# A change to a kernel

A Trainium2 kernel in raw Bass. Each change is traced through the code before it is run; then its result is given, and at the end why.

## The inputs

From the reference program:

~~~python
D_MODEL = 2048
BATCH = 1
SEQ = 256
DEPTH = 2
HEAD_DIM = 128
A_WIDTH = D_MODEL // 2
A_GROUPS = A_WIDTH // 128
CHUNK = 128
B_HEADS = (D_MODEL // 2) // HEAD_DIM
B_WIDTH = B_HEADS * HEAD_DIM
DILATED_PAIRS = ((128, 1), (512, 4), (2048, 16))
ATT_BLOCK = 128
C_HEADS = D_MODEL // HEAD_DIM
C_WIDTH = C_HEADS * HEAD_DIM
D_FF = 4 * D_MODEL
N_EVEN = (DEPTH + 1) // 2
N_ODD = DEPTH // 2
RMS_EPS = 1e-6
LN_EPS = 1e-5
kernel_name = "hybrid_gmlp_dilated_stickbreak_trunk"
_drawn_inputs = setup_inputs
def setup_inputs(seed: int = 0) -> dict:
    key = jax.random.key(seed)
    ks = jax.random.split(key, 16)
    f32 = jnp.float32
    def nrm(k, shape, scale):
        return jax.random.normal(k, shape, f32) * scale
    def gain(k, shape):
        return 1.0 + 0.02 * jax.random.normal(k, shape, f32)
    return {
        "x": jax.random.normal(ks[0], (BATCH, SEQ, D_MODEL), f32),
        "norm_pre_mix": gain(ks[1], (DEPTH, D_MODEL)),
        "norm_post_mix": gain(ks[2], (DEPTH, D_MODEL)),
        "norm_pre_ffn": gain(ks[3], (DEPTH, D_MODEL)),
        "norm_post_ffn": gain(ks[4], (DEPTH, D_MODEL)),
        "ab_w_in": nrm(ks[5], (N_EVEN, D_MODEL, 2 * A_WIDTH + 3 * B_WIDTH), D_MODEL ** -0.5),
        "sgu_ln_g": gain(ks[6], (N_EVEN, A_WIDTH)),
        "sgu_ln_b": nrm(ks[7], (N_EVEN, A_WIDTH), 0.02),
        "sgu_w": nrm(ks[8], (N_EVEN, A_GROUPS, CHUNK, CHUNK), CHUNK ** -0.5),
        "sgu_b": 1.0 + nrm(ks[9], (N_EVEN, A_GROUPS, CHUNK), 0.1),
        "ab_w_out": nrm(ks[10], (N_EVEN, A_WIDTH + B_WIDTH, D_MODEL), (A_WIDTH + B_WIDTH) ** -0.5),
        "sb_w_in": nrm(ks[11], (N_ODD, D_MODEL, 3 * C_WIDTH), D_MODEL ** -0.5),
        "sb_w_out": nrm(ks[12], (N_ODD, C_WIDTH, D_MODEL), C_WIDTH ** -0.5),
        "ffn_w1": nrm(ks[13], (DEPTH, D_MODEL, D_FF), D_MODEL ** -0.5),
        "ffn_w2": nrm(ks[14], (DEPTH, D_FF, D_MODEL), D_FF ** -0.5),
    }
def setup_inputs(seed=0):
    import zlib
    import numpy as np
    out = dict(_drawn_inputs(seed))
    spreads = {}
    factors = {'norm_post_mix': 2.941,
     'norm_pre_ffn': 3.245,
     'norm_post_ffn': 10.363,
     'sgu_ln_g': 6.931,
     'sgu_ln_b': 7.124}
    for name, (base, spread) in spreads.items():
        noise = np.random.default_rng([zlib.crc32(name.encode()), seed]).standard_normal(out[name].shape)
        drawn = base * np.exp(spread * noise) if base else spread * noise
        out[name] = __import__('jax').numpy.asarray(drawn.astype(out[name].dtype))
    for name, factor in factors.items():
        out[name] = (out[name] * factor).astype(out[name].dtype)
    return out
~~~

## The kernel

This version passes the check below. Parts that the changes do not touch are left out, as marked.

~~~python
from contextlib import ExitStack
import numpy as np
import concourse.bass as bass
from concourse import mybir
F32 = mybir.dt.float32
F32R = mybir.dt.float32r
ALU = mybir.AluOpType
ACT = mybir.ActivationFunctionType
AX = mybir.AxisListType
P = 128
T = 256
TB = T // P
D = 2048
KT = D // P
NC = 512
TICKS = KT // 2
QUARTERS = 4
RING = 4
A_W = D // 2
GROUPS = A_W // P
LAYERS = 2
POWERS_TO_X = (1, 5, 8, 11)
X_BANK = (6, 7, 4, 5, 2, 3, 6, 7)
DFF = 4 * D
FGROUPS = DFF // D
HG = 4
L0_HEADS = 8
L1_GROUPS = 4
SCALE = float(P) ** -0.5
RMS_EPS = 1e-6
LN_EPS = 1e-5
TRI = 3 * P
FAR = 1e30
ROW_HALVES = [(b, slice(h * D // 2, (h + 1) * D // 2)) for b in range(TB) for h in range(2)]
X_PARTS = 4
U_IN0, U_OUT0, U_FFN0, U_IN1, U_OUT1, U_FFN1, UNITS = 0, 10, 14, 46, 58, 62, 94
OUT_ORDER = ([(u, s) for u in range(3) for s in range(6)] + [(u, s) for u in range(3) for s in (6, 7)]
             + [(3, s) for s in range(8)])
OUT_BUF = [0, 1, 2, 0]
OUT_POST = {20: 0, 22: 1, 24: 2}
GATE, GATE_HI, GATE_LO = (5, 7, 10, 12), (6, 9, 11, 13), (6, 9, 11, 13)
MIX = (1, 2, 8, 9)
TURNS_GATE = {9: 3, 11: 2, 13: 3, 14: 4, 15: 4}
TURNS_L0 = {11: 4, 12: 4, 13: 4, 14: 4}
TURNS_L1 = {9: 2, 10: 2, 11: 4, 12: 2, 13: 4, 14: 2}
TURNS_K = {17: 4, 18: 4, 19: 4, 20: 4}
def shape_constants():
    p = np.arange(P)[:, None]
    j = np.arange(P)[None, :]
    dist = np.concatenate([p - j, p + P - j, p - j], axis=1)
    causal = dist >= 0
    count = (causal & (dist <= 128)).astype(np.float32) + (causal & (dist % 4 == 0)) + (causal & (dist % 16 == 0))
# ... lines 53 to 58 left out
def trunk_kernel(nc, x_in, pre_mix, post_mix, pre_ffn, post_ffn, ab_w_in, ln_g, ln_b, sgu_w, sgu_b,
                 ab_w_out, sb_w_in, sb_w_out, ffn_w1, ffn_w2, shapes, out):
    ctx = ExitStack()
    with ctx:
        def sb(name, shape, dt=F32):
            return ctx.enter_context(nc.sbuf_tensor(name, shape, dt))
        def sem(name):
            return ctx.enter_context(nc.semaphore(name))
        x_sb = sb("x_sb", [P, TB, D])
        y_sb = sb("y_sb", [P, TB, D])
        act_pair = sb("act_pair", [P, KT, 2, T], F32R)
        hid_hi = sb("hid_hi", [P, KT, T], F32R)
        hid_lo = sb("hid_lo", [P, KT, T], F32R)
        w_raw = sb("w_raw", [P, QUARTERS, 4, NC])
        w_hi = sb("w_hi", [P, RING, 2, NC], F32R)
        w_lo = sb("w_lo", [P, RING, 2, NC], F32R)
        gpost = sb("gpost", [P, D])
        cst = sb("cst", [P, 3 * TRI + 3 * P])
        gpre = sb("gpre", [P, 4 * KT])
        qT = sb("qT", [P, HG, T])
        kT = sb("kT", [P, HG, T])
        v_sb = sb("v_sb", [P, TB, NC])
# ... lines 81 to 86 left out
        ssx = sb("ssx", [P, TB, 2])
        rst = sb("rst", [P, 10])
        neg_half = sb("neg_half", [P, 2])
        warm = sb("warm", [P, 2])
        rs_bc = sb("rs_bc", [P, T])
# ... lines 92 to 96 left out
        ps = ctx.enter_context(nc.psum_tensor("ps", [P, 8, 512], F32))
# ... lines 98 to 100 left out
        va_n = y_sb[:, 0, :].rearrange("p (b c) -> p b c", b=TB)
        uT = y_sb[:, 1, :].rearrange("p (f t) -> p f t", t=T)
# ... lines 103 to 105 left out
        gain_rows = tmp[0:4 * KT, HG - 1, 0:P]
# ... lines 107 to 109 left out
        q_tok, k_tok = k_flat, y_sb[:, 0, 0:T * HG].rearrange("p (b n) -> p b n", b=TB)
        junk = tmp[:, 0:HG, :].rearrange("p h c -> p (h c)")
        junk_x = zs[:, 0:HG, :].rearrange("p h c -> p (h c)")
        gated = [junk[:, i * 512:(i + 1) * 512].rearrange("p (g t) -> p g t", t=T) for i in (1, 2)]
        lng_b, lnb_b = gpost[:, 0:A_W], gpost[:, A_W:D]
# ... lines 115 to 120 left out
        s_row0 = sem("s_row0")
        s_rows = sem("s_rows")
        s_sguw = sem("s_sguw")
        s_sgub = sem("s_sgub")
        s_bias = sem("s_bias")
        raw_landed = [sem(f"raw_landed{i}") for i in range(QUARTERS)]
        s_w0 = sem("s_w0")
        s_w1 = sem("s_w1")
        s_w2 = sem("s_w2")
        s_w0hi = sem("s_w0hi")
        s_w0lo = sem("s_w0lo")
        s_gp = sem("s_gp")
        s_out = sem("s_out")
        hi_ready = sem("hi_ready")
# ... lines 135 to 140 stand in the diff
        s_half = sem("s_half")
        s_warm = sem("s_warm")
        s_mean = sem("s_mean")
        s_pow = sem("s_pow")
        s_prepT = sem("s_prepT")
        s_prep = sem("s_prep")
        s_ssx = sem("s_ssx")
        s_ssy = sem("s_ssy")
        s_yg = sem("s_yg")
        s_ysum = sem("s_ysum")
        s_yl = sem("s_yl")
        s_xupd = sem("s_xupd")
        s_dve = sem("s_dve")
        s_tr = sem("s_tr")
# ... lines 155 to 184 left out
        def _(sp):
            def load_quarter(u, q, w, k0, col):
                if not (isinstance(u, int) and u == 0):
                    sp.wait_ge(lo_ready, 8 * u + (2 * q - 6))
                src = w[bass.ds(k0 + 4 * P * q, 4 * P), bass.ds(col, NC)].rearrange("(k p) n -> p k n", p=P)
                sp.dma_start(w_raw[:, q, :, :], src).then_inc(raw_landed[q], 16)
# ... lines 191 to 193 left out
            def load_out(u0, w):
                at = 0
                for u, s in OUT_ORDER:
                    if s % 2 == 0:
                        sp.wait_ge(lo_ready, 8 * u0 + 2 * at - 6)
                        src = w[4 * P * (s // 2):4 * P * (s // 2 + 1), u * NC:(u + 1) * NC]
                        sp.dma_start(w_raw[:, at % 4, :, :], src.rearrange("(k p) n -> p k n", p=P)
# ... lines 201 to 206 left out
            def load_ffn(u0, layer):
                w1, w2 = ffn_w1[layer], ffn_w2[layer]
                with sp.Fori(0, FGROUPS - 1) as g:
                    with sp.Fori(0, 4) as j:
                        load_unit(u0 + 8 * g + j, w1, 0, (4 * g + j) * NC)
                    with sp.Fori(0, 4) as j:
                        load_unit(u0 + 8 * g + 4 + j, w2, g * D, j * NC)
                load_gain(post_ffn, layer, u0 + 1)
                g = FGROUPS - 1
                with sp.Fori(0, 4) as j:
                    load_unit(u0 + 8 * g + j, w1, 0, (4 * g + j) * NC)
                with sp.Fori(0, 4) as j:
                    load_unit(u0 + 8 * g + 4 + j, w2, g * D, j * NC)
            def load_x(i, cols):
                sp.dma_start(x_sb[:, :, cols], x_in[0][:, cols].rearrange("(b p) d -> p b d", p=P)
                             ).then_inc(s_x[i], 16)
            def load_first(kt, signal):
                sp.dma_start(w_raw[:, 0, kt, :], ab_w_in[0][P * kt:P * (kt + 1), 2 * NC:3 * NC]).then_inc(signal, 16)
            def load_tick(t, signal):
                src, at = ab_w_in[0][2 * P * t:2 * P * (t + 1), 2 * NC:3 * NC], 2 * (t % 2)
                sp.dma_start(w_raw[:, t // 2, at:at + 2, :], src.rearrange("(k p) n -> p k n", p=P)
                             ).then_inc(signal, 16)
            load_x(0, slice(0, D // 8))
            load_first(0, s_w0)
            load_first(1, s_w1)
            load_x(1, slice(D // 8, D // 4))
            load_tick(1, raw_landed[0])
            load_x(2, slice(D // 4, 3 * D // 8))
            load_tick(2, s_w2)
            load_x(3, slice(3 * D // 8, D // 2))
            load_tick(3, raw_landed[1])
            load_x(4, slice(D // 2, D))
            for q in (2, 3):
                load_quarter(0, q, ab_w_in[0], 0, 2 * NC)
# ... lines 241 to 243 left out
            load_unit(1, ab_w_in[0], 0, 3 * NC)
            sp.dma_start(cst[:, P:], shapes[:, :]).then_inc(s_cst, 16)
            for u, c in ((2, 0), (3, 1)):
                load_unit(u, ab_w_in[0], 0, c * NC)
# ... lines 248 to 250 left out
            with sp.Fori(0, 2) as g:
                for i in range(3):
                    load_unit(4 + 3 * g + i, ab_w_in[0], 0, (4 + 2 * i + g) * NC)
# ... lines 254 to 256 left out
            with sp.Fori(0, L1_GROUPS) as g:
                for i in range(3):
                    load_unit(U_IN1 + 3 * g + i, sb_w_in[0], 0, (4 * i + g) * NC)
# ... lines 260 to 262 left out
            def store(b, first, end, done):
                sp.wait_ge(s_xupd, 2 * X_PARTS * 3 + done)
                cols = slice(first * D // (2 * X_PARTS), end * D // (2 * X_PARTS))
                sp.dma_start(out[0, b * P:(b + 1) * P, cols], x_sb[:, b, cols]).then_inc(s_out, 16)
# ... lines 267 to 271 left out
        def _(pool):
# ... lines 273 to 280 left out
            def power(cols):
# ... lines 282 to 284 left out
                nc.gpsimd.tensor_tensor(rst[:, cols], rst[:, cols], neg_half[:, 0:cols.stop - cols.start], ALU.pow
                                        ).then_inc(s_pow, 1)
            rs_y0, rs_y1, rs_x, rs_ln = slice(2, 3), slice(3, 4), slice(6, 8), slice(8, 10)
            power(rs_x)
# ... lines 289 to 291 left out
            power(rs_ln)
            for layer in range(LAYERS):
                for cols in (rs_y0, rs_y1, rs_x):
                    power(cols)
                pool.wait_ge(s_xupd, 2 * X_PARTS * (2 * layer + 1))
                nc.gpsimd.memset(y_sb[:, :, :], 0.0).then_inc(s_y0, 1)
                for cols in (rs_y0, rs_y1, rs_x) if layer == 0 else (rs_y0, rs_y1):
                    power(cols)
        @block.scalar
        def _(act):
            def conv(u, t):
# ... lines 303 to 306 left out
                if not (isinstance(u, int) and 8 * u + t < RING):
                    act.wait_ge(pe_ticks, 8 * u + (t - RING + 1))
                h = 2 * (t % 2)
                nc.scalar.activation(w_hi[:, t % RING, :, :], w_raw[:, t // 2, h:h + 2, :], ACT.Copy
                                     ).then_inc(hi_ready, 1)
            def conv_at(u, t):
                if t < 4:
                    conv(u, t + 4)
                elif not (isinstance(u, int) and u == UNITS - 1):
                    conv(u + 1, t - 4)
            def unit(u, post, extras=None, first=1):
                for t in range(first, TICKS):
# ... lines 319 to 322 left out
                for f in (extras or {}).get(TICKS, []):
# ... lines 324 to 326 left out
            def unit_finished(u):
                act.wait_ge(pe_ticks, 8 * u + 8)
            def nothing():
                pass
            def split_pair(k, j, part):
                for i in range(2):
                    kt = 2 * j + i
                    last = nc.scalar.activation(act_hi[:, kt, part], ps[:, X_BANK[j], i * T + part.start:i * T + part.stop],
                                                ACT.Copy, scale=gpre[:, k * KT + kt:k * KT + kt + 1])
                return last
            def split_block0(k, part):
                act.wait_ge(s_tr0, 2 * k - 1 + part)
                for j in ((0, 1), (2,))[part]:
                    last = split_pair(k, j, slice(0, P))
                last.then_inc(s_ehi0, 1)
            def evacuate(k, j):
                act.wait_ge(s_tr, 8 * k + j + 1)
                part = slice(P, T) if k and j < 3 else slice(0, T)
                split_pair(k, j, part).then_inc(s_ehi, 1)
            def fill(k, u):
                for j in range(8):
# ... lines 348 to 355 left out
                    elif k and 1 <= j < 5:
                        squares_x_half(k, j - 1)
            squares = [0, 0]
            def junk_free():
                for semaphore, n in zip((s_ssx, s_ssy), squares):
                    if n:
                        act.wait_ge(semaphore, n)
            def squares_x_half(k, i):
                b, half = ROW_HALVES[i]
                if k:
                    act.wait_ge(s_xupd, 2 * X_PARTS * (k - 1) + 2 * (i + 1))
                else:
                    for semaphore in ((s_x[4],) if i % 2 else s_x[0:4]):
                        act.wait_ge(semaphore, 16)
                junk_free()
                squares[0] += 1
                nc.scalar.activation(junk_x[:, 0:D // 2], x_sb[:, b, half], ACT.Square,
                                     accum_out=ssx[:, b, i % 2:i % 2 + 1]).then_inc(s_ssx, 1)
            def square_y(src, c, b):
                junk_free()
# ... lines 376 to 381 stand in the diff
                if k < 4:
                    conv(u, 0)
                    conv(u, 1)
# ... lines 385 to 390 stand in the diff
                    if k != 2:
                        conv(u, 2)
                    split_block0(k, 1)
                    fill(k, u)
            def l0_exp(grp):
                act.wait_ge(s_sm, 4 * grp + 4)
                nc.scalar.activation(zs[:, :, :], zs[:, :, :], ACT.Exp).then_inc(s_ex, 1)
            def l0_copy_pT(n):
                act.wait_ge(s_pT, n + 1)
                b = 2 * (n % 2)
                nc.scalar.activation(tmp[:, b:b + 2, :], ps[:, 4 + b:6 + b, 0:TRI], ACT.Copy).then_inc(s_pc, 1)
            def o_hi(n, b, tile):
                act.wait_ge(s_o, n + 1)
                nc.scalar.activation(hid_hi[:, bass.ds(tile, 2), :],
                                     ps[:, 6 + b, :].rearrange("p (h t) -> p h t", t=T), ACT.Copy).then_inc(s_ohi, 1)
# ... lines 406 to 439 left out
            def out_phase(u0, extras, k):
                for t in range(1, 28):
                    for f in extras.get(t, []):
                        f()
                    if t in OUT_POST:
                        act.wait_ge(pe_ticks, 8 * u0 + t)
                        sum_squares_psum(u0, OUT_POST[t])
                    conv_at(u0 + t // 8, t % 8)
                def ready(b):
                    if b == 0:
                        act.wait_ge(s_block0, k)
                    else:
                        act.wait_ge(pe_ticks, 8 * u0 + 32)
                transition(k, u0 + 4, [ps[:, b, :] for b in range(TB)], ready)
            def ffn(u0, layer):
                f0 = 16 * layer
                def squares_of(g, j):
                    u, f = u0 + 8 * g + j, f0 + 4 * g + j
                    unit_finished(u)
# ... lines 459 to 461 left out
                    for b in range(TB):
                        last = nc.scalar.activation(relu_tok[:, b, :], ps[:, 2 * (j % 2) + b, :], ACT.Relu,
                                                    scale=rst[:, 6 + b:7 + b])
                    last.then_inc(f_relu, 1)
                    act.wait_ge(f_relu, f + 1)
                    nc.scalar.activation(sq_tok, relu_tok, ACT.Square).then_inc(f_sq, 1)
                def split_hi(g, j):
                    act.wait_ge(f_turned, f0 + 4 * g + (j + 1))
                    for i in range(0, 4, 2):
                        nc.scalar.activation(hid_hi[:, 4 * j + i:4 * j + i + 2, :], sq_T[:, i:i + 2, :], ACT.Copy
# ... lines 472 to 485 left out
                total = [junk[:, b * NC:(b + 1) * NC] for b in range(TB)]
# ... lines 487 to 489 left out
                for j in range(3):
                    def post(j=j):
                        for b in range(TB):
                            ready(b, j)
                            square_y(total[b], j, b)
# ... lines 495 to 497 left out
                transition(2 * layer + 2, u + 4, total, ready)
            def load_gain_rows(i, g, l, signal):
                act.dma_start(tmp[i * KT:(i + 1) * KT, HG - 1, 0:P], g[l].rearrange("(k p) -> k p", p=P)
# ... lines 501 to 505 left out
            nc.scalar.activation(gpre[:, 0:KT], ps[:, 0, 0:KT], ACT.Copy).then_inc(s_prep, 1)
            for i, (landed, done) in enumerate(((s_w0, s_w0hi), (s_w1, hi_ready))):
                act.wait_ge(landed, 16)
                nc.scalar.activation(w_hi[:, 0, i, :], w_raw[:, 0, i, :], ACT.Copy).then_inc(done, 1)
# ... lines 510 to 514 left out
            def gelu_v(j):
                unit_finished(j)
                act.wait_ge(s_pow, 1)
                for b in range(TB):
                    last = nc.scalar.activation(va_n[:, b, j * NC:(j + 1) * NC], ps[:, 2 * j + b, :], ACT.Gelu,
                                                scale=rst[:, 6 + b:7 + b])
                last.then_inc(act_post, 1)
            def gelu_u(j):
                unit_finished(2 + j)
                for b in range(TB):
                    last = nc.scalar.activation((q_flat, k_flat)[j][:, b, :], ps[:, 2 * j + b, :], ACT.Gelu,
                                                scale=rst[:, 6 + b:7 + b])
                last.then_inc(act_post, 1)
            def gate_hi(m):
                act.wait_ge(s_gate, m + 1)
                nc.scalar.activation(hid_hi[:, 2 * m:2 * m + 2, :],
                                     gated[m % 2], ACT.Copy).then_inc(s_ghi, 1)
            def small_parts():
                act.wait_ge(s_prepT, 2)
                nc.scalar.activation(gpre[:, KT:4 * KT], ps[:, 5, KT:4 * KT], ACT.Copy).then_inc(s_prep, 1)
# ... lines 535 to 555 left out
        def _(dve):
            steps, powers = [0], [0]
            def chain(ins):
                steps[0] += 1
                ins.then_inc(s_dve, 1)
                dve.wait_ge(s_dve, steps[0])
            def conv(u, t):
                dve.wait_ge(hi_ready, 8 * u + (t + 1))
                h = 2 * (t % 2)
                nc.vector.tensor_tensor(w_lo[:, t % RING, :, :], w_raw[:, t // 2, h:h + 2, :],
                                        w_hi[:, t % RING, :, :].bitcast(F32), ALU.subtract).then_inc(lo_ready, 1)
            def conv_at(u, t):
                if t < 4:
                    conv(u, t + 4)
                elif not (isinstance(u, int) and u == UNITS - 1):
                    conv(u + 1, t - 4)
            def unit(u, post, extras=None, first=1):
                for t in range(first, TICKS):
# ... lines 574 to 577 left out
                for f in (extras or {}).get(TICKS, []):
# ... lines 579 to 581 left out
            def unit_finished(u):
                dve.wait_ge(pe_ticks, 8 * u + 8)
            def rsqrt(dst, src, scale, eps):
                nc.vector.tensor_scalar(dst, src, scale, eps, ALU.mult, ALU.add).then_inc(s_mean, 1)
                powers[0] += 1
                dve.wait_ge(s_pow, powers[0])
            def raise_power(ins):
                ins.then_inc(s_mean, 1)
                powers[0] += 1
                return powers[0]
            def update_x(k, b, power, parts):
                dve.wait_ge(s_pow, power)
                dve.wait_ge(s_yl, 2 * k - 1 + b)
                for i in parts:
                    update_cols(b, slice(i * D // X_PARTS, (i + 1) * D // X_PARTS))
            def update_cols(b, cols):
                nc.vector.scalar_tensor_tensor(x_sb[:, b, cols], y_sb[:, b, cols], rst[:, 2 + b:3 + b],
                                               x_sb[:, b, cols], ALU.mult, ALU.add).then_inc(s_xupd, 1)
            def split_pair(k, j, part):
                for i in range(2):
                    kt = 2 * j + i
                    last = nc.vector.scalar_tensor_tensor(
                        act_lo[:, kt, part], ps[:, X_BANK[j], i * T + part.start:i * T + part.stop],
                        gpre[:, k * KT + kt:k * KT + kt + 1], act_hi[:, kt, part].bitcast(F32), ALU.mult, ALU.subtract)
                return last
            def split_block0(k):
                dve.wait_ge(s_ehi0, 2 * k - 1)
                split_pair(k, 0, slice(0, P)).then_inc(s_elo0, 1)
            def evacuate(k, j):
                dve.wait_ge(s_ehi, 8 * k + j + 1)
                part = slice(P, T) if k and j == 0 else slice(0, T)
# ... lines 613 to 623 left out
            def mean_x(k):
                dve.wait_ge(s_ssx, 4 * (k + 1))
                chain(nc.vector.tensor_reduce(rst[:, 4:6], ssx[:, :, :], AX.X, ALU.add))
                return raise_power(nc.vector.tensor_scalar(rst[:, 6:8], rst[:, 4:6], 1.0 / D, RMS_EPS,
                                                           ALU.mult, ALU.add))
            def turn(dst, src, squares):
                for n in squares:
                    tp, fq = n // 4, n % 4
                    rows = src[32 * tp:32 * tp + 32, :, :].rearrange("p b (h q f) -> p b h q f", h=4, q=4)
                    cols = dst[32 * fq:32 * fq + 32, :, :].rearrange("p h (b q t) -> p b h q t", b=TB, q=4)
                    last = nc.vector.transpose(cols[:, :, :, tp, :], rows[:, :, :, fq, :])
                return last
            def turns(plan, dst, src):
                at, extras = 0, {}
                for t, n in plan.items():
                    extras[t] = [lambda a=at, n=n: turn(dst, src, range(a, a + n))]
                    at += n
                return extras
            def merged(*plans):
                every = {}
                for plan in plans:
                    for t, f in plan.items():
                        every[t] = every.get(t, []) + f
                return every
            def transition(k, u, take):
                dve.wait_ge(s_ssy, 8 * (k - 1) + 6)
                chain(nc.vector.tensor_reduce(rst[:, 0:2], ssy[:, :, 0:3], AX.X, ALU.add))
                chain(nc.vector.tensor_scalar(rst[:, 0:2], rst[:, 0:2], 1.0 / D, RMS_EPS, ALU.mult, ALU.add))
                def mean_y(b):
# ... lines 653 to 658 stand in the diff
                held = X_PARTS if k in (1, 3) else X_PARTS - 1
                update_x(k, 0, power, range(held))
                if k < 4:
                    conv(u, 0)
                if k in (1, 3):
# ... lines 664 to 670 stand in the diff
                dve.sem_inc(post_done, 1)
                if k == 4:
                    update_x(k, 1, power, range(X_PARTS - 1))
                    for half in range(2):
                        update_cols(1, slice(D - (2 - half) * D // 8, D - (1 - half) * D // 8))
                    return
                update_x(k, 1, power, range(3))
                evacuate(k, 0)
                conv(u, 1)
                update_x(k, 1, power, range(3, X_PARTS))
                fill(k, u)
            def l0_scores(h, head):
                dve.wait_ge(s_sc, head + 1)
                dve.wait_ge(s_cst, 16)
                nc.vector.scalar_tensor_tensor(zs[:, h, :], far_c, -(2.0 ** -(head + 1)), ps[:, 4 + h, 0:TRI],
                                               ALU.mult, ALU.add).then_inc(s_zs, 1)
            def halves(t):
                return t[:, :, 0:P], t[:, :, P:TRI]
            def l0_max(grp):
                dve.wait_ge(s_zs, 4 * grp + 4)
                for i, z in enumerate(halves(zs)):
                    nc.vector.tensor_reduce(mx[:, i, :], z, AX.X, ALU.max).then_inc(s_sm, 1)
            def l0_less_max(grp):
                dve.wait_ge(s_sm, 4 * grp + 2)
                for i, z in enumerate(halves(zs)):
                    m = mx[:, i, :].unsqueeze(2).broadcast_to([P, HG, z.shape[2]])
                    nc.vector.tensor_tensor(z, z, m, ALU.subtract).then_inc(s_sm, 1)
            def l0_count(grp):
                dve.wait_ge(s_ex, grp + 1)
                chain(nc.vector.tensor_tensor(zs[:, :, :], zs[:, :, :],
                                              count_c.unsqueeze(1).broadcast_to([P, HG, TRI]), ALU.mult))
            def l0_normalise(grp):
                for i, z in enumerate(halves(zs)):
                    chain(nc.vector.tensor_reduce(den[:, i, :], z, AX.X, ALU.add))
                chain(nc.vector.reciprocal(rden[:, :, :], den[:, :, :]))
                for i, z in enumerate(halves(zs)):
                    m = rden[:, i, :].unsqueeze(2).broadcast_to([P, HG, z.shape[2]])
                    nc.vector.tensor_tensor(z, z, m, ALU.mult).then_inc(s_pn, 1)
            def o_lo(n, b, tile):
                dve.wait_ge(s_ohi, n + 1)
                nc.vector.tensor_tensor(hid_lo[:, bass.ds(tile, 2), :], ps[:, 6 + b, :].rearrange("p (h t) -> p h t", t=T),
                                        hid_hi[:, bass.ds(tile, 2), :].bitcast(F32), ALU.subtract).then_inc(s_olo, 1)
# ... lines 713 to 716 left out
            def l1_scores(h, grp):
                dve.wait_ge(s_sc, 4 * grp + (L0_HEADS + h + 1))
                nc.vector.tensor_tensor(zs[:, h, :], ps[:, 4 + h, 0:TRI], mask_c, ALU.add).then_inc(s_zs, 1)
            def l1_softplus(b, grp):
                dve.wait_ge(s_ab, 6 * grp + 3 * b + 3)
                t = tmp[:, 2 * b:2 * b + 2, :]
                nc.vector.scalar_tensor_tensor(t, zs[:, 2 * b:2 * b + 2, :], 0.0, t, ALU.max, ALU.add).then_inc(s_sp, 1)
            def l1_exponent(b, grp):
                dve.wait_ge(s_S, 2 * grp + (b + 1))
                for z, sums in ((zs[:, 2 * b:2 * b + 2, 0:T], ps[:, 6, :]), (zs[:, 2 * b:2 * b + 2, T:TRI], ps[:, 7, 0:T])):
                    last = nc.vector.tensor_tensor(z, z, sums.rearrange("p (h t) -> p h t", h=2), ALU.add)
# ... lines 728 to 737 left out
            def qkv_group(u, extras, q_plan, scores):
                def scaled(i, dst, factor=None):
                    unit_finished(u + i)
                    for b in range(TB):
                        last = nc.vector.tensor_scalar(dst[:, b, :], ps[:, 2 * ((u + i) % 2) + b, :], rst[:, 6 + b:7 + b], factor,
                                                       ALU.mult, *(() if factor is None else (ALU.mult,)))
# ... lines 744 to 753 left out
            def out_phase(u0, extras, k):
                def post(c, t):
                    dve.wait_ge(pe_ticks, 8 * u0 + t)
                    dve.wait_ge(s_gp, 16 * k)
                    cols = slice(c * NC, (c + 1) * NC)
                    for b in (1, 0):
                        if b == 0:
                            dve.wait_ge(s_ssy, 8 * (k - 1) + 2 * c + 1)
                        ins = nc.vector.tensor_tensor(y_sb[:, b, cols], ps[:, 2 * OUT_BUF[c] + b, :], gpost[:, cols],
                                                      ALU.mult)
                        ins.then_inc(s_yg, 1)
                    dve.wait_ge(s_ssy, 8 * (k - 1) + 2 * c + 2)
# ... lines 766 to 773 left out
                def take(b, step):
                    if step:
                        cols = slice(3 * NC, 4 * NC)
                        nc.vector.tensor_tensor(y_sb[:, b, cols], ps[:, b, :], gpost[:, cols], ALU.mult
# ... lines 778 to 780 left out
            def ffn(u0, layer):
# ... lines 782 to 785 left out
                def turned(g, j):
                    def split_lo():
                        for i, done in ((0, f_half), (2, post_done)):
                            dve.wait_ge(f_hi, 2 * f0 + 8 * g + (2 * j + i // 2 + 1))
                            tiles = slice(4 * j + i, 4 * j + i + 2)
                            nc.vector.tensor_tensor(hid_lo[:, tiles, :], sq_T[:, i:i + 2, :],
                                                    hid_hi[:, tiles, :].bitcast(F32), ALU.subtract).then_inc(done, 1)
# ... lines 793 to 797 left out
                def add_y(g, j):
                    u = u0 + 8 * g + 4 + j
                    unit_finished(u)
                    dve.wait_ge(post_done, u)
                    ys = y_sb[:, :, j * NC:(j + 1) * NC]
                    nc.vector.tensor_tensor(ys, ys, bank2(j % 2), ALU.add).then_inc(post_done, 1)
# ... lines 804 to 806 left out
                group_up(0)
                dve.wait_ge(s_y0, layer + 1)
                group_down(0)
                with dve.Fori(1, FGROUPS - 1) as g:
                    group_up(g)
                    group_down(g)
                group_up(FGROUPS - 1)
                u3 = u0 + 8 * (FGROUPS - 1) + 4
                k = 2 * layer + 2
                total = [junk[:, b * NC:(b + 1) * NC] for b in range(TB)]
                def complete(j, b):
                    if j:
                        dve.wait_ge(s_ssy, 8 * (k - 1) + 2 * (j - 1) + b + 1)
# ... lines 820 to 825 stand in the diff
                    return nc.vector.tensor_tensor(y_sb[:, b, cols], total[b], gpost[:, cols], ALU.mult)
                for j in range(3):
                    def post(j=j):
                        unit_finished(u3 + j)
                        dve.wait_ge(post_done, u3 + j)
                        for b in range(TB):
                            complete(j, b)
                        gained(j, 0)
                        gained(j, 1).then_inc(post_done, 1)
                    unit(u3 + j, post, turned(FGROUPS - 1, 3) if j == 0 else None)
                for t in range(1, 4):
                    conv_at(u3 + 3, t)
                def take(b, step):
                    if step == 0:
# ... lines 840 to 845 stand in the diff
                    else:
                        gained(3, b).then_inc(s_yl, 1)
                        dve.wait_ge(s_yl, 2 * k - 1 + b)
                transition(k, u3 + 4, take)
            dve.wait_ge(s_prep, 1)
            dve.wait_ge(s_tr, 1)
            for i in range(2):
                last = nc.vector.tensor_scalar(act_hi[:, i, :], ps[:, X_BANK[0], i * T:(i + 1) * T], gpre[:, i:i + 1], None,
                                               ALU.mult)
            last.then_inc(s_ehi, 1)
            for i, (converted, done) in enumerate(((s_w0hi, s_w0lo), (hi_ready, lo_ready))):
                dve.wait_ge(converted, 1)
                nc.vector.tensor_tensor(w_lo[:, 0, i, :], w_raw[:, 0, i, :], w_hi[:, 0, i, :].bitcast(F32), ALU.subtract
                                        ).then_inc(done, 1)
            fill(0, 0)
            def stats_v(j):
                dve.wait_ge(act_post, j + 1)
                for b in range(TB):
                    last = nc.vector.bn_stats(bn[:, b, j, :], va_n[:, b, j * NC:(j + 1) * NC])
                last.then_inc(post_done, 1)
            def layernorm_v(step):
                if step == 0:
                    dve.wait_ge(post_done, 2)
                    for b in range(TB):
                        chain(nc.vector.bn_aggr(bna[:, b, :], bn[:, b, :, :]))
                    rsqrt(rst[:, 8:10], bna[:, :, 1], 1.0, LN_EPS)
                    for b in range(TB):
                        nc.vector.tensor_scalar(va_n[:, b, :], va_n[:, b, :], bna[:, b, 0:1], rst[:, 8 + b:9 + b],
                                                ALU.subtract, ALU.mult).then_inc(s_ln, 1)
                else:
# ... lines 876 to 878 left out
                    nc.vector.tensor_tensor(va_n, va_n, g, ALU.mult if step == 1 else ALU.add).then_inc(s_ln, 1)
            def turn_u(j):
                dve.wait_ge(act_post, 3 + j)
            def turns_u(j):
                dst, src = uT[:, 4 * j:4 * j + 4, :], (q_flat, k_flat)[j]
                plan = turns({t: 4 for t in range(1, 5)}, dst, src)
                return {**plan, 4: [lambda: turn(dst, src, range(12, 16)).then_inc(post_done, 1)]}
            mixed = junk[:, 0:512].rearrange("p (g c i) -> p g c i", g=2, i=P)
            def gate(m):
# ... lines 888 to 893 left out
                nc.vector.tensor_tensor(mixed, ps[:, 6 + m % 2, :].rearrange("p (g c i) -> p g c i", g=2, i=P), bias,
                                        ALU.add).then_inc(s_sgt, 1)
                dve.wait_ge(s_sgt, m + 1)
                nc.vector.tensor_tensor(gated[m % 2], junk[:, 0:512].rearrange("p (g t) -> p g t", t=T),
                                        uT[:, 2 * m:2 * m + 2, :], ALU.mult).then_inc(s_gate, 1)
            def gate_lo(m):
                dve.wait_ge(s_ghi, m + 1)
                nc.vector.tensor_tensor(hid_lo[:, 2 * m:2 * m + 2, :], gated[m % 2],
                                        hid_hi[:, 2 * m:2 * m + 2, :].bitcast(F32), ALU.subtract).then_inc(s_glo, 1)
# ... lines 903 to 917 left out
            out_phase(U_OUT1, l1_extras(L1_GROUPS - 1), 3)
            ffn(U_FFN1, 1)
        @block.tensor
        def _(pe):
            def mm(dst, lhsT, rhs, start, stop):
                return nc.tensor.matmul(dst, lhsT, rhs, start=start, stop=stop, skip_group_check=True)
            def tick_tokens(buf, s, slot, hi, lo, ready, hi_done=()):
                pe.wait_ge(lo_ready, ready)
                for i in range(2):
                    kt = 2 * s + i
                    for b in range(TB):
                        dst, tok = ps[:, 2 * buf + b, :], slice(b * P, (b + 1) * P)
                        if b not in hi_done:
                            mm(dst, hi[:, kt, tok], w_hi[:, slot, i, :], kt == 0, False)
                        mm(dst, hi[:, kt, tok], w_lo[:, slot, i, :], False, False)
                        last = mm(dst, lo[:, kt, tok], w_hi[:, slot, i, :], False, kt == KT - 1)
                last.then_inc(pe_ticks, 1)
            def closing_ticks(buf, u, k):
                for b in range(TB):
                    for s in range(4, TICKS):
                        if b == 0:
                            pe.wait_ge(lo_ready, 8 * u + s + 1)
                        if b == 1 and s == 7 and k < 4:
                            pe.wait_ge(s_xupd, 2 * X_PARTS * (k - 1) + 1)
# ... lines 942 to 953 stand in the diff
                        last.then_inc(s_block0, 1)
            def first_ticks():
                def products(s, i, act, w):
                    for b in range(TB):
                        last = mm(ps[:, b, :], act[:, 2 * s + i, b * P:(b + 1) * P], w[:, s, i, :],
                                  s == 0 and i == 0 and act is act_hi and w is w_hi, False)
                    return last
                def first_pair(j):
                    pe.wait_ge(s_x[j], 16)
                    for b in range(TB):
                        last = transpose_pair(j, b)
                    last.then_inc(s_tr, 1)
                first_pair(0)
# ... lines 967 to 969 left out
                products(0, 0, act_hi, w_hi)
                pe.wait_ge(hi_ready, 1)
                products(0, 1, act_hi, w_hi)
                first_pair(1)
                pe.wait_ge(s_w0lo, 1)
                products(0, 0, act_hi, w_lo)
                pe.wait_ge(lo_ready, 1)
                products(0, 1, act_hi, w_lo)
                pe.wait_ge(s_elo, 1)
                for i in range(2):
                    last = products(0, i, act_lo, w_hi)
                last.then_inc(pe_ticks, 1)
# ... lines 982 to 984 left out
                for i in range(2):
                    products(1, i, act_hi, w_hi)
                pe.wait_ge(s_elo, 2)
                for i in range(2):
                    products(1, i, act_lo, w_hi)
                late_transposes(0, 2)
                pe.wait_ge(lo_ready, 2)
                for i in range(2):
                    last = products(1, i, act_hi, w_lo)
                last.then_inc(pe_ticks, 1)
            def opening_ticks(k, u, buf):
                for s in range(2):
                    pe.wait_ge(hi_ready, 8 * u + s + 1)
                    pe.wait_ge(s_ehi, 8 * k + s + 1)
                    for i in range(2):
                        mm(ps[:, 2 * buf + 1, :], act_hi[:, 2 * s + i, P:T], w_hi[:, s, i, :], s == 0 and i == 0, False)
                pe.wait_ge(lo_ready, 8 * u + 1)
                pe.wait_ge(s_elo, 8 * k + 1)
                for i in range(2):
                    mm(ps[:, 2 * buf + 1, :], act_hi[:, i, P:T], w_lo[:, 0, i, :], False, False)
                    last = mm(ps[:, 2 * buf + 1, :], act_lo[:, i, P:T], w_hi[:, 0, i, :], False, False)
                last.then_inc(pe_ticks, 1)
                pe.wait_ge(lo_ready, 8 * u + 2)
                for i in range(2):
                    for b in range(TB):
                        mm(ps[:, 2 * buf + b, :], act_hi[:, 2 + i, b * P:(b + 1) * P], w_lo[:, 1, i, :], False, False)
                late_transposes(k, 1)
                pe.wait_ge(s_elo, 8 * k + 2)
                for i in range(2):
                    for b in range(TB):
                        last = mm(ps[:, 2 * buf + b, :], act_lo[:, 2 + i, b * P:(b + 1) * P], w_hi[:, 1, i, :], False, False)
                last.then_inc(pe_ticks, 1)
            def unit(u, buf, hi=act_hi, lo=act_lo, fresh=None, extras=None, before=None, closing=None):
# ... lines 1018 to 1022 left out
                elif fresh is not None:
                    opening_ticks(fresh, u, buf)
                for s in range(0 if fresh is None else 2, TICKS):
# ... lines 1026 to 1031 left out
                    if closing and s == 4:
                        closing_ticks(buf, u, closing)
# ... lines 1034 to 1036 left out
                    tick_tokens(buf, s, s % RING, hi, lo, 8 * u + (s + 1), (0,) if fresh and s == 2 else ())
            def transpose_pair(j, b):
                for i in range(2):
                    kt = 2 * j + i
                    last = nc.tensor.transpose(ps[:, X_BANK[j], i * T + b * P:i * T + (b + 1) * P],
                                               x_sb[:, b, kt * P:(kt + 1) * P], ident)
                return last
            def transposes(k, u):
                def updated(b, j):
                    pe.wait_ge(s_xupd, 2 * X_PARTS * (k - 1) + X_PARTS * b + j // 2 + 1)
                def keep_busy(bank, n):
                    for _ in range(n):
                        mm(ps[:, bank, :], hid_hi[:, 0, 0:P], hid_hi[:, 0:2, :], True, True)
                def block0_hi(s):
                    for i in range(2):
                        mm(ps[:, 0, :], act_hi[:, 2 * s + i, 0:P], w_hi[:, s, i, :], s == 0 and i == 0, False)
# ... lines 1053 to 1060 left out
                block0_lo(w_lo, act_hi, lo_ready, 8 * u + 1)
                transpose_pair(3, 0)
                if k != 2:
                    block0_lo(w_hi, act_lo, s_elo0, k)
# ... lines 1065 to 1069 left out
                if k == 2:
                    block0_lo(w_hi, act_lo, s_elo0, k)
# ... lines 1072 to 1080 left out
            def block0_lo(w, act, ready, value):
                pe.wait_ge(ready, value)
                for i in range(2):
                    mm(ps[:, 0, :], act[:, i, 0:P], w[:, 0, i, :], False, False)
            def late_transposes(k, s):
# ... lines 1086 to 1089 left out
                else:
                    pairs = {1: (4, 5, 6), 2: (7,)}.get(s, ())
                    if s == 1:
                        pe.wait_ge(s_xupd, 2 * X_PARTS * k)
# ... lines 1094 to 1099 left out
            def l0_scores(grp):
# ... lines 1101 to 1105 left out
                for h in range(HG):
                    mm(ps[:, 4 + h, 0:P], qT[:, h, 0:P], kT[:, h, 0:P], True, True)
                    mm(ps[:, 4 + h, P:TRI], qT[:, h, P:T], kT[:, h, :], True, True).then_inc(s_sc, 1)
# ... lines 1109 to 1115 left out
            def values(b, w):
                for i in range(2):
                    vh = slice((2 * b + i) * P, (2 * b + i + 1) * P)
                    mm(ps[:, 6 + b, i * T:(i + 1) * T], v_sb[:, 0, vh], w[:, i, 0:T], i == 0, False)
                    last = mm(ps[:, 6 + b, i * T + P:(i + 1) * T], v_sb[:, 1, vh], w[:, i, T:TRI], False, True)
# ... lines 1121 to 1127 left out
            def l1_scores(grp):
                pe.wait_ge(s_turned, grp + 3)
                pe.wait_ge(s_olo, 2 * grp + 4)
                for h in range(HG):
                    mm(ps[:, 4 + h, 0:T], kT[:, h, 0:P], qT[:, h, :], True, True)
                    mm(ps[:, 4 + h, T:TRI], kT[:, h, P:T], qT[:, h, P:T], True, True).then_inc(s_sc, 1)
            def l1_suffix(b, grp):
# ... lines 1135 to 1140 left out
                early_q1 = early.rearrange("p (h t) -> p h t", h=2)[:, :, P:T]
                late = ps[:, 7, 0:T]
                suffix_r, ones_r = sum_mats[:, 0:P], sum_mats[:, P:2 * P]
                for z, first in ((soft_hi, True), (soft_lo, False)):
                    mm(early, suffix_r, z[:, :, 0:T], first, False)
                    mm(early_q1, ones_r, z[:, :, T:TRI], False, not first)
                    last = mm(late, suffix_r, z[:, :, T:TRI], first, not first)
# ... lines 1148 to 1159 left out
            def out_phase(u0, extras, ready, third_free):
                for t, (u, s) in enumerate(OUT_ORDER):
# ... lines 1162 to 1173 left out
                    tick_tokens(OUT_BUF[u], s, t % RING, hid_hi, hid_lo, 8 * u0 + t + 1)
            def ffn(u0, k):
# ... lines 1176 to 1178 left out
                def down(g, last=False):
# ... lines 1180 to 1186 left out
                    for j in range(4):
                        unit(u0 + 8 * g + 4 + j, j % 2, hid_hi, hid_lo, before=squares_ready,
# ... lines 1189 to 1197 left out
            def warm_up(n, width):
                for _ in range(n):
                    mm(ps[:, 1, 0:width], rs_bc[:, 0:P], rs_bc[:, 0:width], True, True)
            pe.wait_ge(s_warm, 1)
            warm_up(3, T)
            pe.wait_ge(s_id, 1)
            pe.wait_ge(s_row0, 16)
            nc.tensor.transpose(ps[:, 0, 0:KT], gain_rows[0:KT], ident[0:KT, 0:KT]).then_inc(s_prepT, 1)
            def small_parts():
                pe.wait_ge(s_rows, 48)
                nc.tensor.transpose(ps[:, 5, 0:4 * KT], gain_rows, ident[0:4 * KT, 0:4 * KT]).then_inc(s_prepT, 1)
# ... lines 1209 to 1213 left out
            def mix(m):
# ... lines 1215 to 1219 left out
                for i in range(2):
                    g = 2 * m + i
                    for c in range(TB):
                        last = mm(ps[:, 6 + m % 2, i * T + c * P:i * T + (c + 1) * P],
# ... lines 1224 to 1247 left out
_OUT = ((1, T, D), 'float32')
# ... lines 1249 to 1264 left out
~~~

## The check

Each version is built for the chip and then run in the instruction-level simulator with its race detector on. The run must end, and the outputs must be finite and agree with the reference within bounds. A version can fail by a data race, a semaphore race, a deadlock, NaN or inf, wrong values, a read of memory that it has not written, or a refusal by the build. The simulator fills memory that was never written with NaN and refuses most reads of bytes that still belong to an earlier tile.

## Change 1, to the kernel above

~~~diff
--- before.py
+++ after.py
@@ -135,6 +135,9 @@
         lo_ready = sem("lo_ready")
         pe_ticks = sem("pe_ticks")
         s_block0 = sem("s_block0")
+        s_left = sem("s_left")
+        s_ytail = sem("s_ytail")
+        s_tail = sem("s_tail")
         post_done = sem("post_done")
         act_post = sem("act_post")
         s_tril = sem("s_tril")
@@ -376,6 +379,12 @@
                 squares[1] += 1
                 nc.scalar.activation(junk[:, 2 * NC:3 * NC], src, ACT.Square, accum_out=ssy[:, b, c:c + 1]
                                      ).then_inc(s_ssy, 1)
+            def square_tail(src):
+                for h in range(2):
+                    act.wait_ge(s_ytail, h + 1)
+                    cols = slice(h * NC // 2, (h + 1) * NC // 2)
+                    nc.scalar.activation(junk_x[:, cols], src[:, cols], ACT.Square, accum_out=ssx[:, 1, h:h + 1]
+                                         ).then_inc(s_tail, 1)
             def transition(k, u, source, ready):
                 ready(0)
                 square_y(source[0], 3, 0)
@@ -385,6 +394,9 @@
                     split_block0(k, 0)
                 if k == 2:
                     conv(u, 2)
+                if k == 4:
+                    square_tail(source[1])
+                    return
                 ready(1)
                 square_y(source[1], 3, 1)
                 if k < 4:
@@ -653,6 +665,12 @@
                     dve.wait_ge(s_ssy, 8 * (k - 1) + 7 + b)
                     return raise_power(nc.vector.tensor_scalar(rst[:, 2 + b:3 + b], ssy[:, b, 3:4], 1.0 / D,
                                                                rst[:, b:b + 1], ALU.mult, ALU.add))
+                def mean_tail():
+                    dve.wait_ge(s_tail, 1)
+                    chain(nc.vector.tensor_scalar(rst[:, 0:1], ssx[:, 1, 0:1], 1.0 / D, rst[:, 1:2], ALU.mult, ALU.add))
+                    dve.wait_ge(s_tail, 2)
+                    return raise_power(nc.vector.tensor_scalar(rst[:, 3:4], ssx[:, 1, 1:2], 1.0 / D, rst[:, 0:1],
+                                                               ALU.mult, ALU.add))
                 take(0, 0)
                 power = mean_y(0)
                 take(0, 1)
@@ -664,7 +682,7 @@
                     split_block0(k)
                 take(1, 0)
                 update_x(k, 0, power, range(held, X_PARTS))
-                power = mean_y(1)
+                power = mean_y(1) if k < 4 else mean_tail()
                 take(1, 1)
                 if k == 2:
                     split_block0(k)
@@ -820,6 +838,16 @@
                     nc.vector.tensor_tensor(total[b], y_sb[:, b, j * NC:(j + 1) * NC], ps[:, 2 * (j % 2) + b, :],
                                             ALU.add).then_inc(s_ysum, 1)
                     dve.wait_ge(s_ysum, 8 * layer + 2 * j + b + 1)
+                def complete_tail():
+                    dve.wait_ge(s_ssy, 8 * (k - 1) + 6)
+                    for h in range(2):
+                        if h:
+                            unit_finished(u3 + 3)
+                        else:
+                            dve.wait_ge(s_left, 1)
+                        cols, ys = slice(h * NC // 2, (h + 1) * NC // 2), slice(3 * NC + h * NC // 2, 3 * NC + (h + 1) * NC // 2)
+                        nc.vector.tensor_tensor(total[1][:, cols], y_sb[:, 1, ys], ps[:, 3, cols], ALU.add).then_inc(s_ytail, 1)
+                    dve.wait_ge(s_ytail, 2)
                 def gained(j, b):
                     dve.wait_ge(s_gp, 16 * k)
                     cols = slice(j * NC, (j + 1) * NC)
@@ -840,6 +868,9 @@
                         if b == 0:
                             dve.wait_ge(s_block0, k)
                             dve.wait_ge(post_done, u3 + 3)
+                        elif k == 4:
+                            complete_tail()
+                            return
                         else:
                             unit_finished(u3 + 3)
                         complete(3, b)
@@ -942,12 +973,17 @@
                             for j in range(2):
                                 last = transpose_pair(j, 0)
                             last.then_inc(s_tr0, 1)
-                        for i in range(2):
-                            kt = 2 * s + i
-                            dst, tok, slot = ps[:, 2 * buf + b, :], slice(b * P, (b + 1) * P), s % RING
-                            mm(dst, hid_hi[:, kt, tok], w_hi[:, slot, i, :], False, False)
-                            mm(dst, hid_hi[:, kt, tok], w_lo[:, slot, i, :], False, False)
-                            last = mm(dst, hid_lo[:, kt, tok], w_hi[:, slot, i, :], False, kt == KT - 1)
+                        halves = 2 if (k, b, s) == (4, 1, 7) else 1
+                        for h in range(halves):
+                            cols = slice(h * NC // halves, (h + 1) * NC // halves)
+                            for i in range(2):
+                                kt = 2 * s + i
+                                dst, tok, slot = ps[:, 2 * buf + b, cols], slice(b * P, (b + 1) * P), s % RING
+                                mm(dst, hid_hi[:, kt, tok], w_hi[:, slot, i, cols], False, False)
+                                mm(dst, hid_hi[:, kt, tok], w_lo[:, slot, i, cols], False, False)
+                                last = mm(dst, hid_lo[:, kt, tok], w_hi[:, slot, i, cols], False, kt == KT - 1)
+                            if h < halves - 1:
+                                last.then_inc(s_left, 1)
                         if b == 1:
                             last.then_inc(pe_ticks, 1)
                     if b == 0:
~~~

### Trace

1. Hunks in order.
 - Adds semaphores `s_left`, `s_ytail`, `s_tail`.
 - ACT: new `square_tail`, reading `total[1]` in halves, writing `junk_x` (zs) and `ssx[:, 1, h]`, incrementing `s_tail`.
 - ACT `transition`: for k == 4 it calls `square_tail` and returns, skipping `ready(1)` and `square_y(source[1], 3, 1)`.
 - DVE: new `mean_tail` using `rst[:, 0:1]`, `rst[:, 1:2]`, `rst[:, 3:4]`, one `s_mean` raise; selected when k == 4.
 - DVE: new `complete_tail`, two half-width adds from `y_sb[:, 1, ...]` and PSUM `ps[:, 3, cols]` into `total[1]`.
 - DVE `take(1, 0)` for k == 4 goes to `complete_tail`.
 - PE `closing_ticks`: for (k, b, s) == (4, 1, 7) the tick is split into column halves, with `s_left` after the first.

2. Which bank does the split tick write? The last ffn down unit is `unit(u0 + 8 * g + 4 + j, j % 2, ...)`, so j = 3 gives buf = 1. With b = 1 the destination is `ps[:, 2 * buf + b, cols]` = bank 3. h = 0 covers columns 0:256 and h = 1 covers 256:512. Each half has i = 0, 1 with three matmuls: six, then six. The bank agrees with `ps[:, 3, cols]` in `complete_tail`.

3. Are the sums still complete? For h = 0, kt = 14 and 15 are added over columns 0:256 with start False, operands `w_hi[:, 3, i, 0:256]`, `w_lo[:, 3, i, 0:256]`. h = 1 repeats this for 256:512. Nothing has start True, so no has_written bits are cleared, and every column receives the same six products as before. For all other (k, b, s), `halves` is 1 and `cols` is 0:512: unchanged. The `last` of h = 0 increments `s_left` once; the `last` of h = 1 increments `pe_ticks`, as before. Each matmul carries one increment. For b = 0, `s_block0` also stays.

4. Do the new counts meet? `s_left` reaches 1 and is awaited at 1. `s_ytail` reaches 1 and 2; ACT waits 1 then 2, and DVE waits 2. `s_tail` reaches 1 and 2, awaited by `mean_tail`. PE does not wait on any of these, and k == 4 has no `transpose_pair` in the closing ticks. The chain PE, DVE, ACT, DVE, POOL has no loop.

5. Does dropping `square_y(source[1], 3, 1)` strand a wait? It would have brought `s_ssy` to 32. The wait on that value was `mean_y(1)`, with 8*3 + 7 + 1 = 32, now replaced by `mean_tail`. `complete_tail` waits 8*3 + 6 = 30, which the three earlier column groups supply. `mean_y(0)` waits 31, supplied by `square_y(source[0], 3, 0)`. No printed wait is stranded. `raise_power` is still called once, so the last two y powers of the second layer keep their order.

6. Is the arithmetic of `mean_tail` right? `rst[:, 1]` holds the block 1 mean over three groups plus eps. Adding `ssx[:, 1, 0]/D` gives `rst[:, 0]`, and adding `ssx[:, 1, 1]/D` gives `rst[:, 3]`, the slot POOL raises as `rs_y1`. Overwriting `rst[:, 0]` follows `mean_y(0)`, which read it and whose power was awaited in `update_x(k, 0, power, ...)`. `chain` waits for its write before the next read.

7. Can `ssx` or `junk_x` be overwritten early? `ssx` was last read by `mean_x` before the ffn, whose scales the ffn work depends on. `junk_x` columns were last written through `squares_x_half`; `square_y(source[0], 3, 0)` calls `junk_free`, which waits on `s_ssx`. The two tail squares write disjoint columns, 0:256 and 256:512. Other uses of zs lie partly in omitted lines, so they stay open, though no printed line conflicts.

8. Is `total[1]` free for the first half? Its previous reader, the square of group 2, ends at `s_ssy` = 30, which is awaited. The DVE's own `gained(2, 1)` reads it and increments `post_done`; `take(0, 0)` waits `post_done` at u3 + 3. The PSUM operand is fp32, with one PSUM input and one SBUF input, legal on VectorE.

9. When does DVE read bank 3 relative to PE? For h = 0 its only PE wait is `dve.wait_ge(s_left, 1)`. That fires when the sixth matmul of columns 0:256 completes. PE goes straight on, with no wait, to six matmuls into `ps[:, 3, 256:512]`. DVE then issues `tensor_tensor(total[1][:, 0:256], y_sb..., ps[:, 3, 0:256])`. Bytes are disjoint, but both accesses lie in bank 3 over all 128 partitions. The `unit_finished(u3 + 3)` wait comes only for h = 1, after the read.

10. Does anything else keep the pair apart? DVE could be late: before `complete_tail` it performs `mean_y(0)`, `take(0, 1)` and `update_x(k, 0, power, range(held))`. For block 0 it starts after `s_block0` = 4, while PE still has four ticks of block 1, 24 full-width matmuls. At about 216 ns each, warm, that is some 5 µs, so the DVE may arrive before or after. That is timing; no semaphore orders the read against the second six matmuls in either direction. The PSUM page of the Trainium skill says a TensorE write and a VectorE read in one bank and quadrant collide even at disjoint columns, and asks for semaphore guarding by bank.

11. Does the printed code otherwise respect banks? The old block 1 path ran `unit_finished(u3 + 3)` before reading bank 3. In DVE `out_phase`, `post` waits `s_ssy` between two mere reads of a shared bank by ACT and DVE. `first_pair` writes both blocks of a bank before signalling. The discipline is bank-wide, and the new first half leaves it.

12. Weighing: sums, counts and buffers close. The fault met first is the DVE read of bank 3, columns 0:256, unordered with the PE writes of bank 3, columns 256:512, in the final unit. No wrong value or hang is expected before it. The forecast is a reported PSUM bank conflict; a detector comparing only bytes, or late DVE timing in one that looks only at overlap, would be the way to a pass.

Verdict before the run: it fails with a data race (chance of passing: 20 in 100).

### Result

The version failed with a data race.

~~~text
PsumBankConflict: PSUM bank conflict (core 0): DVE READ(ps) and the earlier PE WRITE(ps) both use PSUM bank 3, partitions 0-31, and nothing orders them: the earlier instruction is PE instruction #9359 and engine DVE is only synchronized with PE instructions through #9353.
Prior Instruction I-15935 :  PE Matmult out=[dt.float32@ps_set+1792:[[4096, 128], [1, 256]]] in=[dt.float32r@w_hi_set+3840:[[4096, 128], [1, 256]], dt.float32r@hid_lo_set+3968:[[4096, 128], [1, 128]]] start_tensor_calc=False stop_tensor_calc=True tile_size=(128, 128) tile_position=(0, 0)  update:S[pe_ticks]++1
Current Instruction I-6738 : DVE TensorTensor wait:S[s_left]>=1 out=[dt.float32@tmp_set+512:[[1536, 128], [1, 256]]] in=[dt.float32@y_sb_set+3584:[[4096, 128], [1, 256]], dt.float32@ps_set+1536:[[4096, 128], [1, 256]]] op=AluOpType.add  update:S[s_ytail]++1
~~~

## Trying a fix

Step 9 found it: #9359 is the `pe_ticks` matmul on bank 3, columns 256:512, while `s_left` orders DVE only through #9353. The last half tick must accumulate outside bank 3; bank 4 is idle after transition 3. DVE then adds that part after `unit_finished`.

~~~diff
--- before.py
+++ after.py
@@ -841,11 +841,11 @@
                 def complete_tail():
                     dve.wait_ge(s_ssy, 8 * (k - 1) + 6)
-                    for h in range(2):
-                        if h:
-                            unit_finished(u3 + 3)
-                        else:
-                            dve.wait_ge(s_left, 1)
-                        cols, ys = slice(h * NC // 2, (h + 1) * NC // 2), slice(3 * NC + h * NC // 2, 3 * NC + (h + 1) * NC // 2)
-                        nc.vector.tensor_tensor(total[1][:, cols], y_sb[:, 1, ys], ps[:, 3, cols], ALU.add).then_inc(s_ytail, 1)
+                    left, right = slice(0, NC // 2), slice(NC // 2, NC)
+                    ys_left, ys_right = slice(3 * NC, 3 * NC + NC // 2), slice(3 * NC + NC // 2, 4 * NC)
+                    dve.wait_ge(s_left, 1)
+                    nc.vector.tensor_tensor(total[1][:, left], y_sb[:, 1, ys_left], ps[:, 3, left], ALU.add).then_inc(s_ytail, 1)
+                    chain(nc.vector.tensor_tensor(total[1][:, right], y_sb[:, 1, ys_right], ps[:, 3, right], ALU.add))
+                    unit_finished(u3 + 3)
+                    nc.vector.tensor_tensor(total[1][:, right], total[1][:, right], ps[:, 4, left], ALU.add).then_inc(s_ytail, 1)
                     dve.wait_ge(s_ytail, 2)
                 def gained(j, b):
@@ -979,6 +979,7 @@
                             for i in range(2):
                                 kt = 2 * s + i
-                                dst, tok, slot = ps[:, 2 * buf + b, cols], slice(b * P, (b + 1) * P), s % RING
-                                mm(dst, hid_hi[:, kt, tok], w_hi[:, slot, i, cols], False, False)
+                                dst = ps[:, 4, 0:NC // 2] if h else ps[:, 2 * buf + b, cols]
+                                tok, slot = slice(b * P, (b + 1) * P), s % RING
+                                mm(dst, hid_hi[:, kt, tok], w_hi[:, slot, i, cols], h == 1 and i == 0, False)
                                 mm(dst, hid_hi[:, kt, tok], w_lo[:, slot, i, cols], False, False)
                                 last = mm(dst, hid_lo[:, kt, tok], w_hi[:, slot, i, cols], False, kt == KT - 1)
~~~

After `s_left` PE writes only bank 4, so both DVE reads of bank 3 are ordered behind its last write. The first bank 4 matmul has start True; DVE reads the bank after `unit_finished`, and `chain` guards the in-place add. `s_ytail` still reaches 2. Bank 4 is likely free, since the omitted ffn lines seem to use banks 0 to 3. A hidden `ssx` or `junk_x` race is the remaining risk. Chance of passing: 85 in 100.

The patched version passed the check.

The run confirms the cure: DVE reads bank 3 only after PE's last write there, and the half-tick overlap stays, at the price of one more DVE add and half of bank 4. It was not run on a chip. "The last half tick must accumulate outside bank 3" is too strong: `unit_finished(u3 + 3)` before both reads also orders them, but loses the overlap. That bank 4 is idle was a guess at left-out lines; the run reported no conflict on it.

## Why change 1 failed

The rule comes from the PSUM page of the Trainium skill: accesses by two engines are to be kept apart by bank and quadrant, not by address. That page measured a TensorE write against a VectorE read at disjoint columns of one bank and quadrant raising `PSUM_COLLISION`. Before the change, `unit_finished(u3 + 3)` preceded the read of bank 3 that takes this block's sums of the final unit, so every write of the tick was covered. On a chip the same error is to be expected whenever the two accesses overlap in time (not run).

The trace in hindsight. The forecast was right, and step 9 decided it: the wait on `s_left` covers the first six matmuls and not the second six. Step 10 is false in "24 full-width matmuls": the four block 1 ticks hold 18 full-width matmuls and 12 half-width ones, since tick 7 is split. The total of columns is the same, and the finding does not rest on the count. The doubt in step 12 about a detector that compares only bytes is settled: this one goes by bank. Step 7 rested partly on left-out uses of zs; the patched version keeps `square_tail` as it was and passed, with no conflict reported there.

To carry over. When a matmul tick is split by columns so that another engine can read the first part early, check that the parts lie in different PSUM banks, or that waits order the read against every PE write to that bank and quadrant, whether the write comes before the read or after it. In either case the read must wait for the writes of its own part.
